# A change to a kernel

A Trainium2 kernel in Tile. Each change is traced through the code before it is run; then its result is given, and at the end why.

## The inputs

From the reference program:

~~~python
D_MODEL = 1024
BATCH = 1
SEQ = 1024
DEPTH = 1
RET_HEADS = 4
RET_HEAD_DIM = 128
RET_WIDTH = RET_HEADS * RET_HEAD_DIM
RET_CHUNK = 128
ROPE_BASE = 10000.0
SGU_GROUPS = 4
SGU_GROUP_DIM = 128
SGU_WIDTH = SGU_GROUPS * SGU_GROUP_DIM
SGU_CHUNK = 128
MIX_WIDTH = RET_WIDTH + SGU_WIDTH
PROJ_WIDTH = 4 * RET_WIDTH + 2 * SGU_WIDTH
D_FF = 2816
CONV_WIDTH = 3
EPS = 1e-6
kernel_name = "hymba_style_retention_sgu_convffn"
_first_inputs = setup_inputs
_narrow_inputs = setup_inputs
_drawn_inputs = setup_inputs
def setup_inputs(seed: int = 0) -> dict:
    key = jax.random.key(seed)
    ks = jax.random.split(key, 16)
    f32 = jnp.float32
    nrm = lambda k, shape, scale: jax.random.normal(k, shape, f32) * scale
    return {
        "x": nrm(ks[0], (BATCH, SEQ, D_MODEL), 1.0),
        "mix_norm_g": 1.0 + nrm(ks[1], (DEPTH, D_MODEL), 0.01),
        "w_in": nrm(ks[2], (DEPTH, D_MODEL, PROJ_WIDTH), D_MODEL ** -0.5),
        "ret_norm_g": 1.0 + nrm(ks[3], (DEPTH, RET_WIDTH), 0.01),
        "sgu_ln_g": 1.0 + nrm(ks[4], (DEPTH, SGU_GROUPS, SGU_GROUP_DIM), 0.01),
        "sgu_ln_b": nrm(ks[5], (DEPTH, SGU_GROUPS, SGU_GROUP_DIM), 0.01),
        "sgu_w_s": nrm(ks[6], (DEPTH, SGU_GROUPS, SGU_CHUNK, SGU_CHUNK), SGU_CHUNK ** -0.5),
        "sgu_b_s": 1.0 + nrm(ks[7], (DEPTH, SGU_GROUPS, SGU_CHUNK), 0.01),
        "w_out": nrm(ks[8], (DEPTH, MIX_WIDTH, D_MODEL), MIX_WIDTH ** -0.5),
        "ffn_norm_g": 1.0 + nrm(ks[9], (DEPTH, D_MODEL), 0.01),
        "w_up": nrm(ks[10], (DEPTH, D_MODEL, 2 * D_FF), D_MODEL ** -0.5),
        "conv_w": nrm(ks[11], (DEPTH, CONV_WIDTH, 2 * D_FF), CONV_WIDTH ** -0.5),
        "conv_b": nrm(ks[12], (DEPTH, 2 * D_FF), 0.01),
        "w_down": nrm(ks[13], (DEPTH, D_FF, D_MODEL), D_FF ** -0.5),
        "final_norm_g": 1.0 + nrm(ks[14], (D_MODEL,), 0.01),
    }
def setup_inputs(seed=0):
    import zlib
    import numpy as np
    out = dict(_first_inputs(seed))
    spreads = {}
    factors = {'mix_norm_g': 5.241,
     'ret_norm_g': 8.0,
     'sgu_ln_g': 8.0,
     'sgu_ln_b': 8.0,
     'sgu_b_s': 8.0,
     'ffn_norm_g': 8.0,
     'conv_b': 8.0,
     'final_norm_g': 5.738}
    for name, (base, spread) in spreads.items():
        noise = np.random.default_rng([zlib.crc32(name.encode()), seed]).standard_normal(out[name].shape)
        drawn = base * np.exp(spread * noise) if base else spread * noise
        out[name] = __import__('jax').numpy.asarray(drawn.astype(out[name].dtype))
    for name, factor in factors.items():
        out[name] = (out[name] * factor).astype(out[name].dtype)
    return out
def setup_inputs(seed=0):
    out = dict(_narrow_inputs(seed))
    wider = {'ret_norm_g': 8.2,
     'sgu_ln_g': 11.4,
     'sgu_ln_b': 10.43,
     'sgu_b_s': 8.06,
     'ffn_norm_g': 5.55,
     'conv_b': 5.52,
     'final_norm_g': 6.42}
    for name, times in wider.items():
        mean = out[name].mean()
        out[name] = (mean + times * (out[name] - mean)).astype(out[name].dtype)
    return out
def setup_inputs(seed=0):
    import zlib
    import numpy as np
    out = dict(_drawn_inputs(seed))
    spreads = {}
    factors = {}
    for name, (base, spread) in spreads.items():
        noise = np.random.default_rng([zlib.crc32(name.encode()), seed]).standard_normal(out[name].shape)
        drawn = base * np.exp(spread * noise) if base else spread * noise
        out[name] = __import__('jax').numpy.asarray(drawn.astype(out[name].dtype))
    for name, factor in factors.items():
        out[name] = (out[name] * factor).astype(out[name].dtype)
    return out
~~~

## The kernel

This version passes the check below.

~~~python
import math
from contextlib import ExitStack
import numpy as np
import concourse.bass as bass
import concourse.tile as tile
from concourse import mybir
from concourse._compat import with_exitstack
F32 = mybir.dt.float32
F32R = mybir.dt.float32r
AF = mybir.ActivationFunctionType
ALU = mybir.AluOpType
P = 128
D = 1024
S = 1024
KT = D // P
NCH = S // P
NH = 4
NG = 4
FF = 2816
FT = FF // P
HALF = 512
EPS = 1e-6
PAIR = (P, 2, HALF)
KH = FT // 2
NB = 4 * KH
def host_constants():
    f = np.float32
    half = P // 2
    inv = np.power(10000.0, -np.arange(half) / half).astype(f)
    ang = (np.arange(S, dtype=f)[:, None] * inv[None, :]).astype(f)
    cos, sin = np.cos(ang).astype(f), np.sin(ang).astype(f)
    cosT = np.concatenate([cos.T, cos.T], 0)
    sinT = np.concatenate([sin.T, -sin.T], 0)
    lg = np.log(f(1.0) - np.power(f(2.0), f(-5.0) - np.arange(NH, dtype=f))).astype(f)
    pos = np.arange(P, dtype=f)
    diff = pos[None, :] - pos[:, None]
    scale = f(P ** -0.5)
    dm = np.where(diff[None] >= 0, np.exp(lg[:, None, None] * np.maximum(diff, f(0))[None]), f(0)).astype(f)
    maskT = (dm * scale).transpose(1, 0, 2)
    kdec = (np.exp(lg[:, None] * (f(P) - f(1) - pos)[None]).astype(f) * scale).T
    qdec = np.exp(lg[:, None] * (pos + f(1))[None]).astype(f)
    cdec = np.exp(lg * f(P)).astype(f)
    tri = (pos[:, None] <= pos[None, :]).astype(f)
    return {
        "mq": np.ascontiguousarray(np.stack([maskT, np.broadcast_to(qdec[None], (P, NH, P))], 2).astype(f)),
        "rope": np.ascontiguousarray(np.stack([cosT, sinT], 1).astype(f)),
        "kdec": np.ascontiguousarray(kdec.astype(f)),
        "tri": tri,
        "ident": np.eye(P, dtype=f),
        "cdec": [float(c) for c in cdec],
    }
HC = host_constants()
VEC = {"g1": (0, 8), "g2": (8, 8), "gf": (16, 8), "gr": (24, 4), "lng": (28, 4), "kdec": (32, 4), "cw": (36, 132), "cb": (168, 44)}
NVEC = 212
@with_exitstack
def decoder_layer(ctx, tc, io, out):
    nc = tc.nc
    cp = ctx.enter_context(tc.tile_pool(name="cp", bufs=1))
    up = ctx.enter_context(tc.tile_pool(name="up", bufs=38))
    hp = ctx.enter_context(tc.tile_pool(name="hp", bufs=4))
    wp = ctx.enter_context(tc.tile_pool(name="wp", bufs=3))
    sp = ctx.enter_context(tc.tile_pool(name="sp", bufs=2))
    pp = ctx.enter_context(tc.tile_pool(name="pp", bufs=4, space=bass.MemoryType.PSUM))
    dp = ctx.enter_context(tc.tile_pool(name="dp", bufs=1, space=bass.MemoryType.DRAM))
    def U(name, dt=F32, shape=(P, 1024)):
        return up.tile(list(shape), dt, tag="u", name=name)
    def H(name, shape=(P, 512)):
        return hp.tile(list(shape), F32, tag="h", name=name)
    def A(name):
        return pp.tile([P, HALF], F32, tag="acc", name=name, bufs=5)
    def M(name, shape=(P, 512)):
        return pp.tile(list(shape), F32, tag="sm", name=name, bufs=3)
    def W(name):
        return wp.tile([P, 8, P], F32, tag="w", name=name, bufs=4)
    vec = cp.tile([P, NVEC], F32, name="vec")
    ident = cp.tile([P, P], F32, name="ident")
    ones = cp.tile([P, P], F32, name="ones")
    tri = cp.tile([P, P], F32, name="tri")
    epst = cp.tile([P, 1], F32, name="epst")
    mhalf = cp.tile([P, 8], F32, name="mhalf")
    rc1 = cp.tile([P, 8], F32, name="rc1")
    def V(key, j=None):
        o, n = VEC[key]
        return vec[:, o:o + n] if j is None else vec[:, o + j:o + j + 1]
    hs = lambda t, h: t[:, h * HALF:(h + 1) * HALF]
    cut = lambda n: slice(n * P, (n + 1) * P)
    def split_w(src, name, tile=None, eng=None):
        n = src.shape[1]
        if tile:
            wh, wl = tile(name + "h"), tile(name + "l")
        else:
            wh = wp.tile([P, 8, P], F32R, tag="wh", name=name + "h")
            wl = wp.tile([P, 8, P], F32R, tag="wl", name=name + "l")
        nc.scalar.activation(wh[:, :n], src, AF.Copy)
        (eng or nc.vector).tensor_tensor(wl[:, :n], src, wh[:, :n].bitcast(F32), ALU.subtract)
        return wh, wl
    def split_dma(src, name):
        h, l = [wp.tile([P, 8, P], F32R, tag=f"w{x}", name=name + x) for x in "hl"]
        nc.gpsimd.dma_start(h, src)
        nc.scalar.activation(l, h.bitcast(F32), AF.Copy, scale=-1.0)
        nc.gpsimd.dma_start(l, src, accum_op=ALU.add)
        return h, l
    def load_w(src, name, n=KT, tile=None):
        w = W(name)
        nc.sync.dma_start(w[:, :n], src)
        return split_w(w[:, :n], name, tile)
    def split(src, name):
        h, l = U(name + "h", F32R, src.shape), U(name + "l", F32R, src.shape)
        nc.scalar.activation(h, src, AF.Copy)
        nc.vector.tensor_tensor(l, src, h.bitcast(F32), ALU.subtract)
        return h, l
    def mm(ps, w, r):
        wh, wl = w
        n = len(r)
        for k in range(n):
            rh, rl = r[k]
            for t, (a, b) in enumerate(((wh, rh), (wh, rl), (wl, rh))):
                a = a[k] if isinstance(a, list) else a[:, k]
                nc.tensor.matmul(ps, a, b, start=(k == 0 and t == 0), stop=(k == n - 1 and t == 2))
    def product(ps, w, r, start, part=None):
        wh, wl = w
        n = len(r)
        todo = [(wh, k, b) for k in range(n) for b in r[k]] + [(wl, k, r[k][0]) for k in range(n)]
        for i, (a, k, b) in list(enumerate(todo))[part or slice(None)]:
            nc.tensor.matmul(ps, a[:, k], b, start=(start and i == 0), stop=(i == 3 * n - 1), skip_group_check=not start)
    def UW(name):
        return U(name, F32, (P, 8, P))
    class Unit:
        def __init__(u, ws, R, name, tile=W, kh=4):
            u.wa, u.wb = ws
            u.kh = kh
            u.a = [u.wa[:, o:o + kh] for o in (0, kh)] if not isinstance(u.wa, list) else u.wa
            u.R, u.name, u.tile = R, name, tile
        def sub(u, o, a, b, op=ALU.subtract, eng=None):
            (eng or nc.vector).tensor_tensor(o, a, b, op)
        def prep(u, src, key, eng=None):
            h, l = split_w(src, u.name + key, eng=eng)
            return [(h[:, o:o + u.kh], l[:, o:o + u.kh]) for o in range(0, src.shape[1], u.kh)]
        def prep_a(u, eng=None):
            u.La = u.prep(u.wa, "a", eng)
        def sums_s(u, eng=None):
            k = u.kh
            u.s = s = u.tile(u.name + "s")[:, :2 * k]
            u.sub(s[:, :k], u.wb[:, :k], u.wb[:, k:], ALU.add, eng)
            u.sub(s[:, k:], s[:, :k], u.a[0], eng=eng)
        def split_s(u):
            u.Ls = u.prep(u.s, "b")
        def prep_s(u):
            u.sums_s()
            u.split_s()
        def sums_t(u, eng=None):
            k = u.kh
            u.t = t = u.tile(u.name + "t")[:, :2 * k]
            u.sub(t[:, k:], u.s[:, k:], u.a[1], eng=eng)
            u.sub(t[:, :k], u.a[0], u.wb[:, :k], eng=eng)
        def split_t(u):
            u.Lt = u.prep(u.t, "c")
        def prep_t(u):
            u.sums_t()
            u.split_t()
        def prep_b(u):
            u.Lb = u.prep(u.wb[:, u.kh:], "d")[0]
        def m1(u, bank=A):
            u.X = bank(u.name + "X")
            product(u.X, u.La[0], u.R["R11"], True)
        def n1(u):
            u.s1 = H(u.name + "p1")
            nc.scalar.activation(u.s1, u.X, AF.Copy)
        def m2(u):
            u.Z = A(u.name + "Z")
            product(u.Z, u.La[1], u.R["R21"], True)
        def n2(u):
            u.ra = U(u.name + "ra")
            u.sub(hs(u.ra, 0), u.Z, u.s1, ALU.add)
        def m5(u):
            u.Y = A(u.name + "Y")
            product(u.Y, u.Ls[0], u.R["T1"], True)
        def n5(u):
            u.s5 = H(u.name + "p5")
            nc.scalar.activation(u.s5, u.Y, AF.Copy, scale=-1.0)
        def m6(u):
            product(u.X, u.Ls[1], u.R["T2"], False)
        def n6(u):
            u.s6 = H(u.name + "p6")
            nc.scalar.activation(u.s6, u.X, AF.Copy)
        def m3(u):
            product(u.Y, u.Lt[1], u.R["R22"], False)
        def n3(u):
            u.sub(hs(u.ra, 1), u.s6, u.Y)
        def m7(u):
            product(u.X, u.Lt[0], u.R["T3"], False)
        def n7(u):
            u.rb = U(u.name + "rb")
            u.sub(hs(u.rb, 1), u.X, u.s5, ALU.add)
        def m4(u):
            product(u.X, u.Lb, u.R["T4"], False)
        def n4(u):
            nc.scalar.activation(hs(u.rb, 0), u.X, AF.Copy)
        def p(u, i, *k):
            getattr(u, f"m{i}")(*k)
            getattr(u, f"n{i}")()
    def load_pair(srcs, name, tile=W):
        ws = [tile(f"{name}w{j}")[:, :src.shape[1]] for j, src in enumerate(srcs)]
        for w, src in zip(ws, srcs):
            nc.sync.dma_start(w, src)
        return ws
    def finish(u):
        u.prep_s()
        u.p(5)
        u.p(6)
        u.prep_t()
        u.p(3)
        u.p(7)
        u.prep_b()
        u.p(4)
        return u.ra, u.rb
    def unit(srcs, R, name):
        u = Unit(load_pair(srcs, name), R, name)
        if name[0] == "u":
            h, l = split_dma(srcs[0], name + "a")
            u.La = [(h[:, o:o + 4], l[:, o:o + 4]) for o in (0, 4)]
        else:
            u.prep_a()
        u.p(1)
        u.p(2)
        return finish(u)
    def block(R, key, parts):
        R[key] = []
        for j, p in enumerate(parts):
            h, l = split(p, f"{key}{j}")
            R[key] += [(h[:, m], l[:, m]) for m in range(p.shape[1])]
    def sub2(eng, o, a, b):
        for j in range(2):
            eng.tensor_tensor(o[j], a[j], b[j], ALU.subtract)
    def both(us, *names):
        for n in names:
            for u in us:
                u.p(n) if isinstance(n, int) else getattr(u, n)()
    wk = [H(f"wk0{j}", (P, 4, P)) for j in range(2)]
    wq, wsv = W("wq0"), W("wsv0")
    wv, wg = UW("wv0"), UW("wg0")
    raw = [[U(f"x{half}{j}", F32, PAIR) for j in range(4)] for half in range(2)]
    r11, r21, r12, r22 = raw[0][:2], raw[0][2:], raw[1][:2], raw[1][2:]
    nc.vector.memset(ones, 1.0)
    nc.vector.memset(epst, EPS)
    nc.vector.memset(mhalf, -0.5)
    with tc.manual_schedule(engines={mybir.EngineType.SP}):
        def ldx(half, j):
            nc.sync.dma_start(raw[half][j], io["xT"][:, 2 * j:2 * j + 2, half * HALF:(half + 1) * HALF])
        nc.sync.dma_start(vec, io["vec"])
        nc.sync.dma_start(wk[0], io["w_in"][:, 4, :4])
        ldx(0, 0)
        ldx(0, 1)
        nc.sync.dma_start(wk[1], io["w_in"][:, 4, 4:])
        nc.sync.dma_start(wv, io["w_in"][:, 8])
        ldx(0, 2)
        ldx(0, 3)
        nc.sync.dma_start(wsv, io["w_in"][:, 20])
        ldx(1, 0)
        ldx(1, 1)
        nc.sync.dma_start(wq, io["w_in"][:, 0])
        ldx(1, 2)
        ldx(1, 3)
        nc.sync.dma_start(wg, io["w_in"][:, 12])
    R = {k: [] for k in ("R11", "R21", "T1", "T2", "R22", "T3", "T4")}
    def hi_lo(key, t, j=None):
        h, l = [U(f"{key}{len(R[key])}{i}", F32R, PAIR) for i in "hl"]
        if j is None:
            nc.scalar.activation(h, t, AF.Copy)
            nc.vector.tensor_tensor(l, t, h.bitcast(F32), ALU.subtract)
        else:
            for m in range(2):
                nc.scalar.activation(h[:, m], t[:, m], AF.Identity, scale=V("g1", 2 * j + m))
            for m in range(2):
                nc.vector.scalar_tensor_tensor(l[:, m], t[:, m], V("g1", 2 * j + m), h[:, m].bitcast(F32), ALU.mult, ALU.subtract)
        R[key] += [(h[:, m], l[:, m]) for m in range(2)]
    def gain(t, j):
        for m in range(2):
            nc.scalar.activation(t[:, m], t[:, m], AF.Identity, scale=V("g1", 2 * j + m))
    def combine(o, x, j, y, op=ALU.subtract):
        for m in range(2):
            nc.vector.scalar_tensor_tensor(o[:, m], x[:, m], V("g1", 2 * j + m), y[:, m], ALU.mult, op)
    a0, b0 = us = [Unit([wk, wq], R, "A0"), Unit([wv, wg], R, "B0", UW)]
    g0 = Unit([wsv, None], R, "G0")
    def split_a(u, j):
        h, l = split_w(u.a[j], f"{u.name}a{j}")
        u.La += [(h, l)]
    xn = []
    ss1 = sp.tile([P, 8], F32, tag="ss", name="ss1")
    def load_xn(a, b):
        for n in range(a, b):
            xn.append(U(f"xn{n}"))
            nc.sync.dma_start(xn[n], io["xN"][:, n])
    def squares(a, b):
        for n in range(a, b):
            nc.scalar.activation(xn[n], xn[n], AF.Square, accum_out=ss1[:, n:n + 1])
    with tc.manual_schedule(engines={mybir.EngineType.PE, mybir.EngineType.DVE, mybir.EngineType.Activation}):
        a0.La = []
        split_a(a0, 0)
        hi_lo("R11", r11[0], 0)
        hi_lo("R11", r11[1], 1)
        a0.m1()
        split_a(a0, 1)
        b0.prep_a()
        b0.m1()
        hi_lo("R21", r21[0], 2)
        a0.n1()
        hi_lo("R21", r21[1], 3)
        a0.m2()
        g0.prep_a()
        b0.n1()
        b0.m2()
        gain(r12[0], 0)
        combine(r11[0], r11[0], 0, r12[0])
        a0.n2()
        gain(r12[1], 1)
        g0.m1(M)
        hi_lo("T1", r11[0])
        combine(r11[1], r11[1], 1, r12[1])
        b0.n2()
        a0.sums_s()
        hi_lo("T1", r11[1])
        g0.n1()
        g0.m2()
        a0.split_s()
        a0.m5()
        b0.sums_s()
        g0.n2()
        load_xn(0, 3)
        b0.split_s()
        for j in range(2):
            combine(r11[j], r22[j], 2 + j, r11[j], ALU.add)
        a0.n5()
        b0.m5()
        for j in range(2):
            hi_lo("T2", r11[j])
        b0.n5()
        a0.m6()
        hi_lo("R22", r22[0], 2)
        a0.sums_t()
        hi_lo("R22", r22[1], 3)
        b0.m6()
        a0.split_t()
        b0.sums_t()
        b0.split_t()
        for j in range(2):
            combine(r12[j], r22[j], 2 + j, r12[j])
        a0.n6()
        b0.n6()
        a0.m3()
        b0.m3()
        hi_lo("T3", r12[0])
        hi_lo("T3", r12[1])
        a0.n3()
        a0.m7()
        for j in range(2):
            combine(r21[j], r21[j], 2 + j, r11[j])
        a0.prep_b()
        b0.n3()
        hi_lo("T4", r21[0])
        b0.m7()
        a0.n7()
        hi_lo("T4", r21[1])
        b0.prep_b()
        a0.m4()
        b0.n7()
        squares(0, 3)
        b0.m4()
        a0.n4()
        b0.n4()
    load_xn(3, NCH)
    rope = [U("cosR"), U("sinR")]
    nc.sync.dma_start(ident, io["ident"])
    for j in range(2):
        nc.sync.dma_start(rope[j], io["rope"][:, j])
    nc.sync.dma_start(tri, io["tri"])
    early = [(u.ra, u.rb) for u in us]
    def rstd_columns(ss, width, name):
        n = ss.shape[1]
        ms = sp.tile([P, 8], F32, tag="ms", name=name + "ms")
        nc.vector.tensor_scalar(ms[:, :n], ss, 1.0 / width, EPS, ALU.mult, ALU.add)
        rc = sp.tile([P, 8], F32, tag="rc", name=name + "rc")
        nc.gpsimd.tensor_tensor(rc[:, :n], ms[:, :n], mhalf[:, :n], ALU.pow)
        return rc
    squares(3, NCH)
    nc.vector.tensor_copy(rc1, rstd_columns(ss1, D, "r1"))
    rb1 = U("rb1")
    dg = U("dg", F32, (P, 8, P))
    nc.vector.tensor_tensor(dg, ident.unsqueeze(1).to_broadcast([P, 8, P]), rc1.unsqueeze(2).to_broadcast([P, 8, P]), ALU.mult)
    for half in range(2):
        ps = M(f"r1bc{half}")
        nc.tensor.matmul(ps, ones, dg[:, half * 4:(half + 1) * 4], start=True, stop=True)
        nc.scalar.activation(hs(rb1, half), ps, AF.Copy)
    for j in range(2):
        nc.vector.tensor_tensor(rope[j], rope[j], rb1, ALU.mult)
    mixd = dp.tile([P, 8, S], F32, name="mixd")
    chunks = lambda t: t.rearrange("p (n c) -> p n c", c=P)
    def rotate(t, b):
        nc.vector.tensor_tensor(b[0:64], t[64:128], rope[1][64:128], ALU.mult)
        nc.vector.tensor_tensor(b[64:128], t[0:64], rope[1][0:64], ALU.mult)
        nc.vector.tensor_tensor(t, t, rope[0], ALU.mult)
        nc.gpsimd.tensor_tensor(t, t, b, ALU.add)
    def small4(name, f, n=4):
        ps = M(name, (P, 4, P))
        for j in range(n):
            f(ps[:, j], j)
        return ps
    def mixed(half):
        cols = slice(half * HALF, (half + 1) * HALF)
        rows = [(0, 2), (4, 6), (2, 3), (6, 7)]
        ld = [U(f"mr{half}{a}", F32, (P, b - a, HALF)) for a, b in rows]
        for t, (a, b) in zip(ld, rows):
            nc.sync.dma_start(t, mixd[:, a:b, cols])
        res = []
        for t, (a, b) in zip(ld, rows):
            hi, lo = split(t, f"mx{half}{a}")
            res += [(hi[:, m], lo[:, m]) for m in range(b - a)]
        return res
    MIX = [0, 1, 4, 5, 2, 6, 3, 7]
    for h in range(NH):
        hc = sp.tile([P, 4, P], F32, tag="hc", name=f"hc{h}")
        nc.sync.dma_start(hc[:, 0:2], io["mq"][:, h])
        kT, qT = early[0] if h == 0 else unit([io["w_in"][:, 4 + h], io["w_in"][:, h]], R, f"A{h}")
        kn, sT = U(f"kn{h}", F32, (P, 8, P)), U(f"sT{h}", F32, (P, 8, P))
        rotate(kT, kn.rearrange("p a b -> p (a b)"))
        rotate(qT, sT.rearrange("p a b -> p (a b)"))
        for half in range(2):
            pk = small4(f"pk{h}{half}", lambda o, j: nc.tensor.transpose(o, kT[:, cut(half * 4 + j)], ident))
            nc.scalar.activation(kn[:, half * 4:half * 4 + 4], pk, AF.Identity, scale=V("kdec", h))
        for half in range(2):
            ps = small4(f"pS{h}{half}", lambda o, j: nc.tensor.matmul(o, kT[:, cut(half * 4 + j)], qT[:, cut(half * 4 + j)], start=True, stop=True))
            nc.vector.tensor_tensor(sT[:, half * 4:half * 4 + 4], ps, hc[:, 0].unsqueeze(1).to_broadcast([P, 4, P]), ALU.mult)
        qd = chunks(qT)
        nc.gpsimd.tensor_tensor(qd, qd, hc[:, 1].unsqueeze(1).to_broadcast([P, 8, P]), ALU.mult)
        vT, sg = early[1] if h == 0 else unit([io["w_in"][:, 8 + h], io["w_in"][:, 12 + h]], R, f"B{h}")
        v = chunks(vT)
        pv = [small4(f"pv{h}{half}", lambda o, j: nc.tensor.transpose(o, vT[:, cut(half * 4 + j)], ident)) for half in range(2)]
        for half in range(2):
            nc.vector.tensor_tensor(v[:, half * 4:half * 4 + 4], pv[half], rc1[:, half * 4:half * 4 + 4].unsqueeze(2).to_broadcast([P, 4, P]), ALU.mult)
        nc.vector.tensor_tensor(sg, sg, rb1, ALU.mult)
        nc.scalar.activation(sg, sg, AF.Silu)
        pkv = [small4(f"pkv{h}{half}", lambda o, j: nc.tensor.matmul(o, kn[:, half * 4 + j], v[:, half * 4 + j], start=True, stop=True), 4 - half) for half in range(2)]
        st = kn
        for n in range(NCH - 1):
            src = pkv[n // 4][:, n % 4]
            if n == 0:
                nc.vector.tensor_copy(st[:, 0], src)
            else:
                nc.vector.scalar_tensor_tensor(st[:, n], st[:, n - 1], HC["cdec"][h], src, ALU.mult, ALU.add)
        ss = sp.tile([P, 8], F32, tag="ss", name=f"oss{h}")
        def attend(n):
            def f(o, j):
                nc.tensor.matmul(o, sT[:, n + j], v[:, n + j], start=True, stop=(n + j == 0))
                if n + j:
                    nc.tensor.matmul(o, qd[:, n + j], st[:, n + j - 1], start=False, stop=True)
            return f
        pos = [small4(f"po{h}{half}", attend(half * 4)) for half in range(2)]
        for half, po in enumerate(pos):
            lo = half * 4
            on = sT[:, lo:lo + 4]
            for j in range(4):
                nc.scalar.activation(on[:, j], po[:, j], AF.Square, accum_out=ss[:, lo + j:lo + j + 1])
            rc = rstd_columns(ss[:, lo:lo + 4], P, f"o{h}{half}")
            nc.vector.tensor_tensor(on, po, rc[:, :4].unsqueeze(2).to_broadcast([P, 4, P]), ALU.mult)
            pt = small4(f"pt{h}{half}", lambda o, j: nc.tensor.transpose(o, on[:, j], ident))
            nc.vector.scalar_tensor_tensor(hs(sg, half), pt.rearrange("p a b -> p (a b)"), V("gr", h), hs(sg, half), ALU.mult, ALU.mult)
        if h < NH - 1:
            nc.sync.dma_start(mixd[:, h], sg)
        g = h
        ws, cb = hc[:, 2], hc[:, 3]
        nc.sync.dma_start(ws, io["wsT"][:, g])
        nc.gpsimd.tensor_tensor(ws, ws, tri, ALU.mult)
        lb = sp.tile([P, P], F32, tag="lb", name=f"lb{g}", bufs=1)
        nc.sync.dma_start(lb, io["lnb"][g].partition_broadcast(P))
        nc.sync.dma_start(cb, io["bs"][g].partition_broadcast(P))
        pc = M(f"pc{g}", (P, P))
        nc.tensor.matmul(pc, lb, ws, start=True, stop=True)
        nc.vector.tensor_tensor(cb, pc, cb, ALU.add)
        if g:
            svT, u = unit([io["w_in"][:, 20 + g], io["w_in"][:, 16 + g]], R, f"G{g}")
        else:
            g0.wb = W("G0w1")
            nc.sync.dma_start(g0.wb, io["w_in"][:, 16])
            svT, u = finish(g0)
        if g == NG - 1:
            mx = [mixed(0), None]
            direct = [split(sg, "mx3")]
        nc.vector.tensor_tensor(u, u, rb1, ALU.mult)
        nc.scalar.activation(u, u, AF.Gelu)
        sv = chunks(svT)
        pt = [small4(f"psv{g}{half}", lambda o, j: nc.tensor.transpose(o, svT[:, cut(half * 4 + j)], ident)) for half in range(2)]
        bst = sp.tile([P, 8, 6], F32, tag="bst", name=f"bst{g}")
        mv = sp.tile([P, 8, 2], F32, tag="mv", name=f"mv{g}")
        for n in range(NCH):
            nc.scalar.activation(sv[:, n], pt[n // 4][:, n % 4], AF.Gelu, scale=rc1[:, n:n + 1])
        for n in range(NCH):
            nc.vector.bn_stats(bst[:, n], sv[:, n])
            nc.vector.bn_aggr(mv[:, n], bst[:, n])
        rv = rstd_columns(mv[:, :, 1], 1.0, f"v{g}")
        for n in range(NCH):
            nc.vector.tensor_scalar(sv[:, n], sv[:, n], mv[:, n, 0:1], rv[:, n:n + 1], ALU.subtract, ALU.mult)
        if g == NG - 1:
            mx[1] = mixed(1)
        pm = [small4(f"pmx{g}{half}", lambda o, j: nc.tensor.matmul(o, sv[:, half * 4 + j], ws, start=True, stop=True)) for half in range(2)]
        for half in range(2):
            m = sv[:, half * 4:half * 4 + 4]
            nc.vector.scalar_tensor_tensor(m, pm[half], V("lng", g), cb.unsqueeze(1).to_broadcast([P, 4, P]), ALU.mult, ALU.add)
            (nc.gpsimd if g < NG - 1 else nc.vector).tensor_tensor(hs(u, half), hs(svT, half), hs(u, half), ALU.mult)
        if g < NG - 1:
            nc.sync.dma_start(mixd[:, 4 + g], u)
    class Norm:
        def __init__(u, parts, name):
            u.parts, u.name, u.n = parts, name, parts[0].shape[1]
        def columns(u):
            nb = u.n // P
            pc = M(u.name + "pc", (P, nb * len(u.parts)))
            for i, t in enumerate(u.parts):
                for j in range(nb):
                    nc.tensor.matmul(pc[:, i * nb + j:i * nb + j + 1], t[:, cut(j)], ones[:, :1], start=True, stop=True)
            rc = sp.tile([P, 8], F32, tag="rc", name=u.name + "rc")
            if len(u.parts) > 1:
                nc.vector.reduce_sum(rc[:, :nb], pc.rearrange("p (a b) -> p b a", b=nb), axis=mybir.AxisListType.X)
                pc = rc[:, :nb]
            nc.scalar.activation(rc[:, :nb], pc, AF.Sqrt, scale=1.0 / D, bias=epst)
            nc.vector.reciprocal(rc[:, :nb], rc[:, :nb])
            u.dg = H(u.name + "dg")[:, :u.n].rearrange("p (a b) -> p a b", b=P)
            nc.vector.tensor_tensor(u.dg, ident.unsqueeze(1).to_broadcast([P, nb, P]), rc[:, :nb].unsqueeze(2).to_broadcast([P, nb, P]), ALU.mult)
        def spread(u):
            u.rs = M(u.name)[:, :u.n]
            nc.tensor.matmul(u.rs, ones, u.dg, start=True, stop=True)
            return u.rs
    x2d = dp.tile([P, 8, S], F32, name="x2d")
    direct.append(split(u, "mx7"))
    for half in range(2):
        mx[half] += [tuple(hs(t, half) for t in d) for d in direct]
    R = {}
    sqs = [H(f"sq{th}") for th in range(2)]
    xr = [{}, {}]
    wo = {}
    KEEP = (0, 1, 4, 5, 6, 7)
    ORDER = [6, 7, 4, 5, 2, 3]
    Ur = lambda name: U(name, F32R, (P, 8, P))
    class Out:
        def __init__(u, th, n):
            u.th, u.n, u.cols = th, n, slice(th * HALF, (th + 1) * HALF)
            u.w = wo.pop(n) if n in wo else load_w(io["w_out"][:, n], f"wo{th}{n}", tile=Ur if th == 0 and n in KEEP[2:] else None)
            if th == 0 and n in KEEP:
                wo[n] = u.w
            if n % 2 == 0:
                t = U(f"xr{th}{n}", F32, PAIR)
                nc.sync.dma_start(t, io["xT"][:, n:n + 2, u.cols])
                xr[th][n // 2] = t
        def product(u):
            u.ps = A(f"po{u.th}{u.n}")
            mm(u.ps, [[t[:, k] for k in MIX] for t in u.w], mx[u.th])
        def residual(u):
            u.y = xr[u.th][u.n // 2][:, u.n % 2]
            nc.vector.tensor_tensor(u.y, u.ps, u.y, ALU.add)
            if u.n % 2:
                nc.sync.dma_start(x2d[:, u.n - 1:u.n + 1, u.cols], xr[u.th][u.n // 2])
        def square(u):
            u.sq = sqs[u.th] if u.n == 0 else H(f"xq{u.th}{u.n}")
            nc.scalar.activation(u.sq, u.y, AF.Square)
        def add(u):
            if u.n:
                nc.vector.tensor_tensor(sqs[u.th], sqs[u.th], u.sq, ALU.add)
        def all(u):
            for f in (u.product, u.residual, u.square, u.add):
                f()
    def prescaled(th):
        return [U(f"nx{th}{j}", F32, PAIR) for j in range(4)]
    def prescale(nx, th, n):
        nc.scalar.activation(nx[n // 2][:, n % 2], xr[th][n // 2][:, n % 2], AF.Identity, scale=V("g2", n))
    def scale(eng, t, rs):
        eng.tensor_tensor(t, t, rs.unsqueeze(1).to_broadcast(list(PAIR)), ALU.mult)
    for th, n in [(0, 0), (0, 1), (1, 0), (1, 1)]:
        Out(th, n).all()
    for n in range(2, 8):
        Out(0, n).all()
    nx0 = prescaled(0)
    for n in range(8):
        prescale(nx0, 0, n)
    with tc.manual_schedule(engines={mybir.EngineType.PE}):
        Out(1, ORDER[0]).all()
        nr = Norm([sqs[0]], "r20")
        nr.columns()
        Out(1, ORDER[1]).all()
        rs = nr.spread()
    for t in nx0:
        scale(nc.vector, t, rs)
    r11, r21 = nx0[:2], nx0[2:]
    block(R, "R11", r11)
    block(R, "R21", r21)
    for n in ORDER[2:3]:
        Out(1, n).all()
    us = u0, u1 = [Unit(load_pair([io["w_up"][:, i], io["w_up"][:, FT + i]], f"u{i}", UW), R, f"u{i}", UW) for i in range(2)]
    for u in us:
        h, l = split(u.wa, u.name + "a")
        u.La = [(h[:, o:o + 4], l[:, o:o + 4]) for o in (0, 4)]
    outs = [Out(1, n) for n in ORDER[3:]]
    for o in outs[:-2]:
        o.all()
    u2 = Unit(load_pair([io["w_up"][:, 2], io["w_up"][:, FT + 2]], "u2"), R, "u2")
    u2.prep_a()
    nx1 = prescaled(1)
    for n in [0, 1] + ORDER[:-2]:
        prescale(nx1, 1, n)
    r12, r22 = nx1[:2], nx1[2:]
    o1, o2 = outs[-2:]
    def sub(o, a, b):
        nc.vector.tensor_tensor(o, a, b, ALU.subtract)
    def block_of(key, parts):
        R[key] = []
        for j, t in enumerate(parts):
            h, l = split(t, f"{key}{j}")
            R[key] += [(h[:, m], l[:, m]) for m in range(2)]
    with tc.manual_schedule(engines={mybir.EngineType.PE, mybir.EngineType.DVE, mybir.EngineType.Activation}):
        o1.product()
        o1.residual()
        o1.square()
        prescale(nx1, 1, o1.n)
        o1.add()
        u0.prep_s()
        o2.product()
        o2.residual()
        o2.square()
        prescale(nx1, 1, o2.n)
        u1.sums_s()
        u0.X = A("u0X")
        product(u0.X, u0.La[0], R["R11"], True)
        nr = Norm([sqs[1], o2.sq], "r21")
        nr.columns()
        u0.Z = A("u0Z")
        product(u0.Z, u0.La[1], R["R21"], True, slice(0, 6))
        rs = nr.spread()
        product(u0.Z, u0.La[1], R["R21"], True, slice(6, 12))
        u1.split_s()
        u0.n1()
        for j in range(2):
            scale(nc.vector, r12[j], rs)
            sub(r11[j], r11[j], r12[j])
        u0.n2()
        u1.p(1)
        block_of("T1", r11)
        u1.p(2)
        for j in range(2):
            scale(nc.vector, r22[j], rs)
            nc.vector.tensor_tensor(r11[j], r22[j], r11[j], ALU.add)
        u2.p(1, M)
        u2.m2()
        block_of("T2", r11)
        u2.n2()
        u0.sums_t()
        u0.split_t()
        u0.p(5)
        block_of("R22", r22)
        u1.p(5)
        u1.sums_t()
        for j in range(2):
            sub(r12[j], r22[j], r12[j])
        u0.p(6)
        u1.split_t()
        u1.p(6)
        block_of("T3", r12)
        u0.p(3)
        sub2(nc.vector, r21, r21, r11)
        u1.p(3)
        block_of("T4", r21)
        u0.p(7)
        u1.p(7)
        both(us, "prep_b", 4)
    early = [(u.ra, u.rb) for u in us]
    BLK = {k: i for i, k in enumerate(("R11", "R21", "R22", "T1", "T3", "T4", "T2"))}
    gbs = [dp.tile([P, 7, n, HALF], F32, name=f"gb{n}") for n in (KH - 1, 1)]
    halves = lambda t: t.rearrange("p (a b) -> p a b", b=HALF)
    class Taps:
        def __init__(u, r, i):
            u.r, u.i = r, i
        def last(u):
            u.t = U(f"cv{u.i}")
            nc.scalar.activation(u.t, u.r, AF.Identity, scale=V("cw", 88 + u.i), bias=V("cb", u.i))
        def tap(u, d):
            nc.vector.scalar_tensor_tensor(u.t[:, d:], u.r[:, :S - d], V("cw", 88 - 44 * d + u.i), u.t[:, d:], ALU.mult, ALU.add)
        def all(u):
            u.last()
            u.tap(1)
            u.tap(2)
            return u.t
    def silu(t):
        nc.scalar.activation(t, t, AF.Silu)
    def gate(i, a, b, eng=None):
        (eng or nc.vector).tensor_tensor(a, a, b, ALU.mult)
        g[i] = halves(a)
    g = {}
    def conv(ra, rb, i):
        a = Taps(ra, i).all()
        silu(a)
        gate(i, a, Taps(rb, FT + i).all())
    def blocks_of(j):
        e, o = g.pop(2 * j), g.pop(2 * j + 1)
        gb, j = gbs[j // (KH - 1)], j % (KH - 1)
        nc.gpsimd.dma_start(gb[:, 0, j], e[:, 0])
        nc.gpsimd.dma_start(gb[:, 1:3, j], o)
        for x, y, z in ((e[:, 0], e[:, 1], e[:, 0]), (e[:, 1], o[:, 1], e[:, 1]), (o[:, 1], o[:, 1], e[:, 0]), (o[:, 0], o[:, 0], o[:, 1])):
            nc.gpsimd.tensor_tensor(x, y, z, ALU.subtract)
        nc.gpsimd.dma_start(gb[:, 3:5, j], e)
        nc.gpsimd.dma_start(gb[:, 5:7, j], o)
    class Up(Unit):
        def __init__(u, i):
            u.i = i
            super().__init__(load_pair([io["w_up"][:, j] for j in (i, FT + i)], f"u{i}"), R, f"u{i}")
            u.prep_a()
    KEY = {1: "R11", 2: "R21", 5: "T1", 6: "T2", 7: "T3", 4: "T4", 3: "R22"}
    SEQ = [2, 1, 5, 6, 3, 7, 4]
    wd = io["w_down"]
    a1, a2, b1, b2 = [wd[:, i, j] for i in range(2) for j in range(2)]
    SRC = {1: [a1], 2: [a2], 4: [b2], 5: [b1, b2], 6: [a1], 3: [a2], 7: [a1, b1]}
    sums = {}
    act = {i: [] for i in SEQ}
    wts = {i: [] for i in SEQ}
    def load_act(i, j):
        n = min(2, KH - 2 * j)
        src = gbs[0][:, BLK[KEY[i]], 2 * j:2 * j + 2] if n == 2 else gbs[1][:, BLK[KEY[i]]]
        if n == 2:
            h, l = [U(f"g{i}{j}{x}", F32R, PAIR) for x in "hl"]
        else:
            e = U(f"g{i}{j}e", F32R, PAIR)
            h, l = e[:, :1], e[:, 1:]
        x = l.bitcast(F32)
        (nc.gpsimd if i == SEQ[0] else nc.sync).dma_start(x, src)
        nc.scalar.activation(h, x, AF.Copy)
        nc.vector.tensor_tensor(l, x, h.bitcast(F32), ALU.subtract)
        act[i] += [(h[:, m], l[:, m]) for m in range(n)]
    def last_act(i, x):
        e = U(f"g{i}e", F32R, PAIR)
        nc.scalar.activation(e[:, 0], x, AF.Copy)
        nc.vector.tensor_tensor(e[:, 1], x, e[:, 0].bitcast(F32), ALU.subtract)
        act[i].append((e[:, 0], e[:, 1]))
    def load_wt(i, t):
        lo, n = 8 * t, min(8, NB - 8 * t)
        raw = []
        if i == 5:
            sums[t] = U(f"ds{t}", F32, (P, 8, P))
            raw.append(sums[t][:, :n])
        else:
            for m in range(len(SRC[i])):
                raw.append(W(f"wd{i}{t}{m}")[:, :n])
        for m, src in enumerate(SRC[i]):
            if i == 5 and m:
                nc.gpsimd.dma_start(raw[0], src[:, lo:lo + n], accum_op=ALU.add)
            else:
                nc.sync.dma_start(raw[m], src[:, lo:lo + n])
        w = raw[0]
        if i in (6, 3):
            s = sums[t][:, :n]
            x, y = {6: (s, w), 3: (w, s)}[i]
            nc.vector.tensor_tensor(s, x, y, ALU.subtract)
            w = s
        elif i == 7:
            nc.vector.tensor_tensor(w, w, raw[1], ALU.subtract)
        h, l = split_w(w, f"wd{i}{t}", tile=(lambda name: U(name, F32R, (P, 8, P))) if i == 2 and t % 2 == 0 or i == SEQ[-1] and t < 4 else None)
        wts[i] += [(h[:, m], l[:, m]) for m in range(n)]
    x2 = [None] * 8
    def load_x2(n):
        x2[n] = U(f"x2{n}")
        nc.sync.dma_start(x2[n], x2d[:, n])
    def down(ps, i, p, start, ks, stop, cols=slice(0, HALF)):
        first = start
        todo = [(k, s) for k in ks for s in range(2)] + [(k, 2) for k in ks]
        for n, (k, s) in enumerate(todo):
            w, r = wts[i][p * KH + k], act[i][k]
            nc.tensor.matmul(ps, w[s // 2], r[s % 2][:, cols], start=first, stop=stop and n == len(todo) - 1, skip_group_check=True)
            first = False
    def acc(n, half, ps):
        o = hs(x2[n], half)
        nc.vector.tensor_tensor(o, ps, o, ALU.add)
    PREP = {2: [(load_act, j) for j in range(5)]}
    for i in SEQ[1:]:
        PREP[i] = [(f, int(j)) for f, j in zip([load_act, load_act, load_wt] * 3 + [load_wt] * 3, "010231452345")]
        if i == 1:
            PREP[i] = [(load_act, j) for j in range(5)] + [(load_wt, j) for j in range(6)]
    def prep(i, n):
        for f, j in PREP[i][:n]:
            f(i, j)
        PREP[i] = PREP[i][n:]
    todo = [*early, finish(u2)]
    done = 0
    def conv_next():
        nonlocal done
        conv(*todo[done], done)
        if done % 2:
            blocks_of(done // 2)
        done += 1
    for i in range(3, FT - 2):
        todo.append(unit([io["w_up"][:, i], io["w_up"][:, FT + i]], R, f"u{i}"))
        while len(todo) - done > max(0, 3 - (i - 3) // 3):
            conv_next()
    while done < len(todo):
        conv_next()
    manual = ExitStack()
    manual.enter_context(tc.manual_schedule(engines={mybir.EngineType.PE}))
    us = [Up(i) for i in (FT - 2, FT - 1)]
    for u in us:
        u.tile = UW
        u.p(1)
    both(us, "sums_s", "split_s", 2, "sums_t")
    prep(2, 1)
    both(us, 5)
    prep(2, 1)
    both(us, "split_t", 6)
    prep(2, 1)
    both(us, 3)
    load_wt(2, 0)
    prep(2, 1)
    both(us, 7, "prep_b")
    prep(2, 1)
    load_wt(2, 1)
    both(us, 4)
    load_wt(2, 2)
    for i, u in enumerate(us):
        conv(u.ra, u.rb, FT - 2 + i)
        load_wt(2, 3 + i)
        prep(1, 1)
    load_wt(2, 5)
    prep(1, 3)
    load_x2(0)
    load_x2(2)
    e, o = g[FT - 2], g[FT - 1]
    last_act(2, o[:, 0])
    last1 = U("g1e", F32R, PAIR)
    nc.scalar.activation(last1[:, 0], e[:, 0], AF.Copy)
    nc.vector.tensor_tensor(last1[:, 1], e[:, 0], last1[:, 0].bitcast(F32), ALU.subtract)
    blocks_of(KH - 1)
    sq = U("sq3")
    class Block:
        def __init__(u, b0, nb):
            u.blk, u.nb, u.key, u.n, u.t = slice(b0, b0 + nb), nb, b0, 0, None
        def square(u, n, add=True):
            u.t = H(f"x3q{u.key}{n}")[:, :u.nb] if u.n else sq[:, u.blk]
            nc.scalar.activation(u.t, x2[n][:, u.blk], AF.Square)
            if add and u.n:
                nc.vector.tensor_tensor(sq[:, u.blk], sq[:, u.blk], u.t, ALU.add)
            u.n += 1
        def norm(u, last=False):
            u.nr = Norm([sq[:, u.blk]] + [u.t] * last, f"r3{u.key}")
            u.nr.columns()
        def store(u, n):
            y = x2[n][:, u.blk]
            nc.vector.scalar_tensor_tensor(y, y, V("gf", n), u.nr.rs, ALU.mult, ALU.mult)
            nc.sync.dma_start(out[:, n, u.blk], y)
    ba, bb, bc = Block(HALF, HALF), Block(0, 256), Block(256, 256)
    X = [None] * 4
    Z = [M(f"dZ{p}") for p in range(3)] + [A("dZ3")]
    for p in range(4):
        down(Z[p], 2, p, True, range(KH - 1), False)
        prep(1, 1)
    for p in range(4):
        down(Z[p], 2, p, False, [KH - 1], True)
        if p:
            load_x2(2 * p + 2) if p < 3 else None
        acc(2 * p, 0, Z[p])
    prep(1, 20)
    act[1].append((last1[:, 0], last1[:, 1]))
    for i, nxt in zip(SEQ[1:-1], SEQ[2:]):
        for p in range(4):
            prep(nxt, 3)
            if i in (1, 6, 7):
                if i == 1:
                    X[p] = A(f"dX{p}")
                ps = X[p]
            else:
                if i == 5:
                    load_x2(2 * p + 1)
                ps = M(f"dY{i}{p}")
            down(ps, i, p, i in (1, 5, 3), range(KH), True)
            for n, half in {1: [(0, 0)], 5: [(0, 1), (1, 1)], 6: [(0, 1)], 3: [(0, 1)], 7: [(1, 1)]}[i]:
                acc(2 * p + n, half, ps)
            if i == 7:
                for b in (ba, bb, bc):
                    b.square(2 * p)
    manual.close()
    with tc.manual_schedule(engines={mybir.EngineType.PE, mybir.EngineType.DVE, mybir.EngineType.Activation}):
        def squares(b, ns):
            return [lambda n=n: b.square(n) for n in ns]
        def stores(b, ns):
            return [lambda n=n: b.store(n) for n in ns]
        todo = [squares(ba, (1, 3)), squares(ba, (5, 7)), [ba.norm], [lambda: ba.nr.spread()] + stores(ba, range(2)),
                stores(ba, range(2, 6)), [bb.norm] + stores(ba, range(6, 8)), [lambda: bb.nr.spread()] + stores(bb, range(8)), []]
        for k in range(8):
            s, p = divmod(k, 4)
            b = (bb, bc)[s]
            ps = X[p][:, b.blk]
            down(ps, 4, p, False, range(KH), True, b.blk)
            y = x2[2 * p + 1][:, b.blk]
            nc.vector.tensor_tensor(y, ps, y, ALU.add)
            b.square(2 * p + 1, k < 7)
            for f in todo[k]:
                f()
        bc.norm(True)
        bc.nr.spread()
        for n in range(8):
            bc.store(n)
def kernel(**inputs):
    import concourse.bacc as bacc
    from concourse.bass_utils import run_bass_kernel_spmd
    a = {k: np.asarray(v) for k, v in inputs.items()}
    c = np.ascontiguousarray
    def cols(w, kt):
        j = w.shape[1] // P
        return c(w.reshape(kt, P, j, P).transpose(1, 2, 0, 3))
    def per_part(v):
        return v.reshape(-1, P).T
    x = a["x"][0]
    vec = np.concatenate([
        per_part(a["mix_norm_g"][0]), per_part(a["ffn_norm_g"][0]), per_part(a["final_norm_g"]),
        per_part(a["ret_norm_g"][0]), per_part(a["sgu_ln_g"][0]), HC["kdec"],
        per_part(a["conv_w"][0]), per_part(a["conv_b"][0])], axis=1)
    arrays = {
        "xT": c(x.T.reshape(KT, P, S).transpose(1, 0, 2)),
        "xN": c(x.reshape(NCH, P, D).transpose(1, 0, 2)),
        "w_in": cols(a["w_in"][0], KT),
        "w_out": cols(a["w_out"][0], KT),
        "w_up": cols(a["w_up"][0], KT),
        "w_down": c(cols(a["w_down"][0], FT).reshape(P, 4, 2, FT // 2, 2, P).transpose(0, 2, 4, 1, 3, 5).reshape(P, 2, 2, NB, P)),
        "vec": c(vec),
        "wsT": c(a["sgu_w_s"][0].transpose(2, 0, 1)),
        "lnb": c(a["sgu_ln_b"][0]),
        "bs": c(a["sgu_b_s"][0]),
        **{k: HC[k] for k in ("rope", "mq", "tri", "ident")},
    }
    nc = bacc.Bacc("TRN2", target_bir_lowering=False, num_devices=1)
    io = {k: nc.dram_tensor(f"in_{k}", v.shape, F32, kind="ExternalInput").ap() for k, v in arrays.items()}
    out = nc.dram_tensor("out_0", (P, KT, S), F32, kind="ExternalOutput").ap()
    with tile.TileContext(nc, schedule_with_timeline_sim=True) as tc:
        decoder_layer(tc, io, out)
    r = run_bass_kernel_spmd(nc, [{f"in_{k}": v for k, v in arrays.items()}], core_ids=[0])
    o = r.results[0]["out_0"]
    return c(o.transpose(2, 1, 0).reshape(1, S, D))
~~~

## The check

Each version is built for the chip and then run in the instruction-level simulator with its race detector on. The run must end, and the outputs must be finite and agree with the reference within bounds. A version can fail by a data race, a semaphore race, a deadlock, NaN or inf, wrong values, a read of memory that it has not written, or a refusal by the build. The simulator fills memory that was never written with NaN and refuses most reads of bytes that still belong to an earlier tile. Tile gives a tile its slot at its first write; tiles of one tag take their slots in the order in which the code first writes them, while other ready work may be reordered; a deadlock over slots is found when the kernel is built.

## Change 1, to the kernel above

~~~diff
--- before.py
+++ after.py
@@ -343,6 +343,8 @@
         a0.split_t()
         b0.sums_t()
         b0.split_t()
+        g0.wb = W("G0w1")
+        nc.sync.dma_start(g0.wb, io["w_in"][:, 16])
         for j in range(2):
             combine(r12[j], r22[j], 2 + j, r12[j])
         a0.n6()
@@ -364,10 +366,20 @@
         b0.prep_b()
         a0.m4()
         b0.n7()
-        squares(0, 3)
+        g0.sums_s()
+        squares(0, 1)
+        g0.split_s()
         b0.m4()
         a0.n4()
+        squares(1, 2)
+        g0.sums_t()
+        g0.m5()
         b0.n4()
+        squares(2, 3)
+        g0.m6()
+        g0.n5()
+        g0.split_t()
+        g0.n6()
     load_xn(3, NCH)
     rope = [U("cosR"), U("sinR")]
     nc.sync.dma_start(ident, io["ident"])
@@ -479,9 +491,11 @@
         if g:
             svT, u = unit([io["w_in"][:, 20 + g], io["w_in"][:, 16 + g]], R, f"G{g}")
         else:
-            g0.wb = W("G0w1")
-            nc.sync.dma_start(g0.wb, io["w_in"][:, 16])
-            svT, u = finish(g0)
+            for i in (3, 7):
+                g0.p(i)
+            g0.prep_b()
+            g0.p(4)
+            svT, u = g0.ra, g0.rb
         if g == NG - 1:
             mx = [mixed(0), None]
             direct = [split(sg, "mx3")]
~~~

### Trace

1. The hunks, in order.
   - Hunk 1: `g0.wb = W("G0w1")` and its `nc.sync.dma_start` move into the manual block, after `b0.split_t()`. This touches tag `w` (4 slots) and the SP queue.
   - Hunk 2: `squares(0, 3)` is cut into three calls. Between them come `g0.sums_s`, `split_s`, `sums_t`, `m5`, `m6`, `n5`, `split_t`, `n6`. These touch tags `w`, `wh`/`wl` (3 each), `h` (4), `acc` (5), and the G0X bank of tag `sm` (3).
   - Hunk 3: `finish(g0)` becomes `p(3)`, `p(7)`, `prep_b`, `p(4)`, and `svT, u` are taken from `g0.ra, g0.rb`.

2. Tag `w`, for the moved load. `b0` uses `UW`, and `wk` sits in tag `h`. First writes run wsv0, wq0, A0s (`a0.sums_s`), A0t (`a0.sums_t`), G0w1, G0s, G0t. The first four fill the slots. Does G0w1 find one?
   - A0s is read by `a0.split_s`, and last by `u.sub(t[:, k:], u.s[:, k:], u.a[1])` inside `a0.sums_t`, which is printed before the new lines. G0w1 waits for that DVE instruction and nothing later.
   - SP is not among the engines of this manual block, and `load_xn(0, 3)` is traced before it. Nothing that `a0.sums_t` needs comes after the load on SP. The wait has no way back to itself.

3. Tag `w`, for G0s and G0t. At `g0.sums_s`, wsv0 is live (`u.a[0]`, later `u.a[1]`) and so is G0w1. A0t was finished by `a0.split_t`. wq0 was last read by `a0.prep_b`, on ACT and DVE, earlier in both orders. G0s takes one of these and G0t the other. The live set is wsv0, G0w1, G0s, G0t: exactly four, with no fifth until `unit` for A1. By then `sums_t` has released wsv0. G0w1 stays until `g0.prep_b`, which is traced before A1's loads, so those loads do not hold it up.

4. Tags `wh`/`wl`, three slots each. The sequence late in the block is A0c, B0c, A0d, B0d, G0b, G0c.
   - A0d takes a slot freed by `a0.m6` or `b0.m6`. B0d takes A0c's after `a0.m7`.
   - G0b (`g0.split_s`) needs B0c's, which is freed by `b0.m7`. On PE the order is `b0.m7`, `a0.m4`, `b0.m4`, `g0.m5`, `g0.m6`. `b0.m7` needs T3, B0c and `b0.n6`, all before `split_s` on ACT and DVE. So ACT waits there on work that does not wait on ACT's later instructions.
   - G0c (`g0.split_t`) takes A0d's after `a0.m4`, whose inputs are T4 and A0d, both written before it.
   G0c is then held through the first head, until `g0.p(7)`. Does anything there want `wh`? For h == 0 both `unit` calls are replaced by `early[...]`, so nothing does. G0d gets one of the other two slots.

5. Tag `h`, four slots: wk00, wk01, A0p1, B0p1, G0p1, A0p5, B0p5, A0p6, B0p6, G0p5, G0p6. wk00 and wk01 end at `a0.sums_t`, so A0p6 and B0p6 take their slots. Before `g0.n5`, A0p6 ended at `a0.n3`, B0p6 at `b0.n3`, A0p5 at `a0.n7` and B0p5 at `b0.n7`. All four are on DVE ahead of the new work, so G0p5 and G0p6 are placed at once. Holding them across the head leaves two slots that the head does not ask for: its tiles are `U`, `sp` and `M`.

6. Tag `acc`, five banks. First writes are A0X, B0X, A0Z, B0Z, G0Z, A0Y, B0Y, then the new early G0Y. A0Y reuses A0Z after `a0.n2`, and B0Y reuses B0Z after `b0.n2`. Must G0Y wait for a bank whose reader sits behind `g0.m5`? G0Z was read by `g0.n2`, long before, so its bank is free. G0Y then lives until `g0.n3`. The head uses only `M` banks, which leaves G0Y undisturbed.

7. Tag `sm`. G0X is first written at `g0.m1(M)` and lives until `g0.n4`, as it did before. Two banks remain for the head. `pv` is a list of two live banks, and so are `pkv` and `pos`; each pair fits in two. When `r1bc0` and `r1bc1` are produced, they have the same two. The change does not lengthen this hold.

8. Values and PSUM order. The dataflow required is X = La0·R11, read by `n1`; `m6` adds to X, read by `n6`; `m7` adds, then `m4` adds. For Y, `m5` starts, `n5` reads the negative, `m3` adds, `n3` reads.
   - In the new order `g0.n1` comes before `g0.m6`, and `g0.n6` is in the block before `g0.m7` outside.
   - `g0.n5` is traced after `g0.m6`, but it reads Y, which `m6` does not touch. It is still ahead of `g0.m3`, which overwrites Y's partial sum.
   - `m6` uses `start=False` on G0X. The Trainium skill's PSUM page says that a matmul without `first_mm` adds where the written-bit is set, and that a `first_mm` over the same bank and quadrants clears it. G0X owns its bank alone, and all 128 partitions by 512 columns were set by `m1`. The same holds for G0Y between `m5` and `m3` across the head, since no other tile holds that bank.
   The partial sums stay what they were.

9. Operands of the moved steps.
   - `g0.m5` reads `R["T1"]` and `g0.m6` reads `R["T2"]`. Each has had both `hi_lo` calls, so `len(r)` is 4 and k runs 0, 1, 2, 3 against `Ls[0]` and `Ls[1]`, four blocks each.
   - `g0.wb` is None at construction and assigned before `sums_s`, which reads `wb[:, :4]` and `wb[:, 4:]`; the DMA fills all eight.
   - `sums_t` reads `u.s[:, 4:]` after `sums_s` wrote it, and `a[1]` is `wsv[:, 4:8]`. `Lt` is set by `split_t` before `p(3)`.
   - `R` is not rebound until after the heads, so R22, T3 and T4 are intact for the tail.
   - `g0.ra` was created in `n2`, its second half comes from `n3`; `n7` creates `rb`, and `n4` fills its other half.
   The new operations on DVE and ACT are `tensor_tensor` from SBUF and activations from SBUF or PSUM, all on partitions 0 to 127.

10. Tag `u`, 38 slots. G0's sums use `W`, so no new U tile appears; G0rb is still made in `n7` at its old place. xn1 and xn2 live slightly longer. After `b0.n7` no U tile is first written before the block ends. At the end the live set is 28 R tiles, A0ra, B0ra, G0ra, A0rb, B0rb and up to three xn: 36. xn3 and xn4 fit, and later ones follow the squares. ACT's squares wait only for xn DMAs issued earlier. `ss1` columns 0, 1, 2 are still written once each, before `rstd_columns(ss1, ...)` reads them.

11. Engine neighbours. ACT runs square 0, G0b high, `a0.n4`, square 1, `b0.n4`, square 2, `n5`, G0c high, `n6`. `b0.n4` waits for `b0.m4`, and `n6` for `g0.m6`. DVE runs `sums_s`, G0b low, `sums_t`, G0c low. Each waits on something earlier in PE's, ACT's or DVE's list or on the DMA of G0w1 or of an xn tile, so the three lists merge without a cycle. The cross-engine waits are Tile's own, derived from tile accesses, and no hand-written wait was removed.

12. Weighing. The riskiest new access is G0w1's early write into the full `w` tag. It is closed by `u.sub(t[:, k:], u.s[:, k:], u.a[1], eng=eng)` in `a0.sums_t`, the last reader of A0s. Next is G0Y's long hold, closed by `g0.n2` having freed its bank and the head using none of tag `acc`. No fault was found; the forecast is that the version should pass, with some doubt left for the tight slot counts.

Verdict before the run: it passes the check (chance of passing: 91 in 100).

### Result

The version passed the check.

## Why change 1 passed

A near version deadlocked:

~~~text
DeadlockException: Deadlock detected!
Tile lb1_1182 (needed by I-1183, InstDMACopy from kernel.py::485) is waiting for a slot of tag 'lb' of pool 'sp' (bufs=1); all of that tag's slots are held by lb0_699.
Tile hc2_1378 (needed by I-1379, InstDMACopy from kernel.py::433) is waiting for a slot of tag 'hc' of pool 'sp' (bufs=2); all of that tag's slots are held by hc0_581, hc1_814.
Tile A0t_348 (needed by I-349, InstTensorTensor from kernel.py::135) is waiting for a slot of tag 'w' of pool 'wp' (bufs=4); all of that tag's slots are held by A0s_247, G0w1_117, wq0_84, wsv0_85.
If the tiles on a line above must be live at the same time, raise bufs= for their tag or give some of them another tag.
[cut]
~~~

From that version to this one:

~~~diff
--- before.py
+++ after.py
@@ -282,6 +282,5 @@
             nc.vector.scalar_tensor_tensor(o[:, m], x[:, m], V("g1", 2 * j + m), y[:, m], ALU.mult, op)
     a0, b0 = us = [Unit([wk, wq], R, "A0"), Unit([wv, wg], R, "B0", UW)]
-    g0 = Unit([wsv, W("G0w1")], R, "G0")
-    nc.sync.dma_start(g0.wb, io["w_in"][:, 16])
+    g0 = Unit([wsv, None], R, "G0")
     def split_a(u, j):
         h, l = split_w(u.a[j], f"{u.name}a{j}")
@@ -345,4 +344,6 @@
         b0.sums_t()
         b0.split_t()
+        g0.wb = W("G0w1")
+        nc.sync.dma_start(g0.wb, io["w_in"][:, 16])
         for j in range(2):
             combine(r12[j], r22[j], 2 + j, r12[j])
~~~

The easiest place to break was tag `w`, with its four slots. The first writes run wsv0, wq0, A0s, A0t, then G0w1. `u.sub(t[:, k:], u.s[:, k:], u.a[1], eng=eng)` in `a0.sums_t` needs A0s and A0t together and is the last reader of A0s. The G0w1 load now stands after `b0.split_t()`, so it can take A0s's slot.

The near version loaded G0w1 before the manual block. Its message lists A0s, G0w1, wq0 and wsv0 as the holders while A0t waits at the `tensor_tensor` of `sub`. None of them could leave. A0s is read by the very `sums_t` that writes A0t, wq0 is needed until `a0.prep_b`, wsv0 until `g0.sums_t`, and G0w1 until `g0.prep_b`. The first two come later in the pinned order, and `g0.prep_b` comes after the manual block. The lines on `lb1` and `hc2` are likely knock-on waits.

The deciding rule comes from the task's description of Tile and from the message: a slot is taken at first write, in code order within a tag, and all of a tag's holders must be counted. Later, wsv0, G0w1, G0s and G0t fill exactly four slots, after A0t and wq0 are done. The pass settles nothing about the chip.

The trace in hindsight. Steps 2 and 3 decided it: they placed G0w1 after A0t in tag `w`, named `a0.sums_t` as A0s's last reader, and counted four live tiles at `g0.sums_t`. The near version's message names the same tag, with G0w1 among the holders and A0t waiting. Recounted and right: 28 R tiles and 36 live `u` tiles of 38, G0Z's bank freed by `g0.n2` for G0Y, and the `wh` slots freed by `b0.m7` and `a0.m4`. No step that the verdict rests on is false. Step 1 is loose on one point: `g0.m6`, `g0.n5`, `g0.split_t` and `g0.n6` stand after the third `squares` call, as step 11 has it, and `g0.sums_s` stands before the first, not between the calls. The result settles the doubt about tight slot counts in the build. No step rested on left-out lines.

To carry over. When a load is hoisted into a manually ordered block, list its tag's first writes in code order and check that each step needing two tiles of that tag at once still finds a slot whose holder's last reader comes earlier.
